# A change to a kernel

A Trainium2 kernel in raw Bass. Each change is traced through the code before it is run; then its result is given, and at the end why.

## The inputs

From the reference program:

~~~python
D_MODEL = 1024
BATCH = 1
SEQ = 2048
DEPTH = 1
CHUNK = 64
RET_HEADS = 4
RET_DK = 128
RET_DV = 128
GDN_HEADS = 4
GDN_DK = 128
GDN_DV = 128
CONV_WIDTH = 4
D_FF = 4 * D_MODEL
ROPE_BASE = 10000.0
NORM_EPS = 1e-6
RET_QK_W = RET_HEADS * RET_DK
RET_W = RET_HEADS * RET_DV
GDN_QK_W = GDN_HEADS * GDN_DK
GDN_W = GDN_HEADS * GDN_DV
MIX_W = RET_W + GDN_W
CONV_CH = 2 * GDN_QK_W + GDN_W
D_IN = 2 * RET_QK_W + 2 * RET_W + 2 * GDN_QK_W + 2 * GDN_W + 2 * GDN_HEADS
N_MOD = 6
kernel_name = "hybrid_retention_gdn_adaln_block"
_drawn_inputs = setup_inputs
def setup_inputs(seed: int = 0) -> dict:
    key = jax.random.key(seed)
    ks = jax.random.split(key, 20)
    f32 = jnp.float32
    nrm = lambda k, shape, s: jax.random.normal(k, shape, f32) * s
    dt = jnp.exp(jax.random.uniform(ks[7], (DEPTH, GDN_HEADS), f32, np.log(1e-3), np.log(1e-1)))
    return {
        "x": nrm(ks[0], (BATCH, SEQ, D_MODEL), 1.0),
        "c": nrm(ks[1], (BATCH, D_MODEL), 1.0),
        "ada_w": nrm(ks[2], (DEPTH, D_MODEL, N_MOD * D_MODEL), 0.5 * D_MODEL ** -0.5),
        "ada_b": nrm(ks[3], (DEPTH, N_MOD * D_MODEL), 0.02),
        "norm_mix_w": 1.0 + nrm(ks[4], (DEPTH, D_MODEL), 0.02),
        "w_in": nrm(ks[5], (DEPTH, D_MODEL, D_IN), D_MODEL ** -0.5),
        "conv_w": nrm(ks[6], (DEPTH, CONV_WIDTH, CONV_CH), CONV_WIDTH ** -0.5),
        "a_log": jnp.log(jax.random.uniform(ks[8], (DEPTH, GDN_HEADS), f32, 1.0, 16.0)),
        "dt_bias": dt + jnp.log(-jnp.expm1(-dt)),
        "ret_norm_w": 1.0 + nrm(ks[9], (DEPTH, RET_W), 0.02),
        "gdn_norm_w": 1.0 + nrm(ks[10], (DEPTH, GDN_DV), 0.02),
        "w_out": nrm(ks[11], (DEPTH, MIX_W, D_MODEL), MIX_W ** -0.5),
        "norm_mlp_w": 1.0 + nrm(ks[12], (DEPTH, D_MODEL), 0.02),
        "w_ff1": nrm(ks[13], (DEPTH, D_MODEL, D_FF), D_MODEL ** -0.5),
        "w_ff2": nrm(ks[14], (DEPTH, D_FF, D_MODEL), D_FF ** -0.5),
        "norm_final_w": 1.0 + nrm(ks[15], (D_MODEL,), 0.02),
    }
def setup_inputs(seed=0):
    import zlib
    import numpy as np
    out = dict(_drawn_inputs(seed))
    spreads = {}
    factors = {'norm_mix_w': 8.0,
     'a_log': 2.884,
     'ret_norm_w': 28.47,
     'gdn_norm_w': 27.304,
     'norm_mlp_w': 21.592,
     'norm_final_w': 7.884}
    for name, (base, spread) in spreads.items():
        noise = np.random.default_rng([zlib.crc32(name.encode()), seed]).standard_normal(out[name].shape)
        drawn = base * np.exp(spread * noise) if base else spread * noise
        out[name] = __import__('jax').numpy.asarray(drawn.astype(out[name].dtype))
    for name, factor in factors.items():
        out[name] = (out[name] * factor).astype(out[name].dtype)
    return out
~~~

## The kernel

This version passes the check below. Parts that the changes do not touch are left out, as marked.

~~~python
from contextlib import ExitStack
import numpy as np
import concourse.bass as bass
from concourse import mybir
ACT = mybir.ActivationFunctionType
ALU = mybir.AluOpType
AX = mybir.AxisListType
F32 = mybir.dt.float32
F32R = mybir.dt.float32r
P = 128
D = 1024
SEQ = 2048
NT = 512
NB = SEQ // NT
KT = D // P
HEADS = 4
UNITS = NB * HEADS
SUB = NT // P
CHUNK = 64
FF = 4 * D
EPS = 1e-6
DK = 128
TAPS = 4
HIST = TAPS - 1
UNIT = 8
GK, GQ, GV, RK, RQ, RV, RG, GZ = range(UNIT)
FFG = 4
NG = FF // P // FFG
NRAW = 2
HALVES = 4
STAGES = 3
SLOTS = 64
PAR_MASK = 32
PAR = PAR_MASK + P
(C_RETW, C_GDNW, C_QDEC, C_KDEC, C_SDEC) = range(12, 17)
GSTEPS = 21
RING = 4
PROJ, OUT, FF1, FF2 = range(4)
def dense_plan():
    def proj(n, i):
        return (PROJ, n, i, 0)
    def even(count):
        return [(s + 1) * count // SLOTS - s * count // SLOTS for s in range(SLOTS)]
    def ff(b, g):
        return [(FF1, b, g, i) for i in range(FFG)], [(FF2, b, g, i) for i in range(FFG)]
# ... lines 46 to 115 left out
TILES, WINDOWS = dense_plan()
TILE_AT = {t: g for g, t in enumerate(TILES)}
def steps(n, s):
    first, per = WINDOWS[n]
    at = first + sum(per[:s])
    return range(at, at + per[s])
def weight_index(tile):
    kind, b, x, y = tile
    if kind == PROJ:
        return b % HEADS * UNIT + x
    if kind == OUT:
        return HEADS * UNIT + x
    return HEADS * UNIT + KT + 2 * FFG * x + (FFG if kind == FF2 else 0) + y
HIDDEN_AFTER = {}
# ... lines 130 to 136 left out
GROUP_OF, TAKEN = [], []
# ... lines 138 to 151 left out
NORMS = [("h", 0), ("h", 1), ("m", 0), ("h", 2), ("f", 0), ("m", 1), ("h", 3), ("f", 1), ("m", 2), ("m", 3), ("f", 2),
         ("f", 3)]
ADA_SLOTS = ((20, 21, 25, 29, 35, 37, 38, 41),) + ((6, 10, 11, 15, 21, 25, 26, 29),) * 3
ADA_PARTS = 4 * KT
ADA_AFTER = ((8, 8, 9, 10, 11, 11, 11, 11),) + ((5, 6, 6, 7, 8, 9, 9, 10),) * 3
PER_WINDOW = 12
NORM_M = {34: (0, 1), 35: (2, 3), 36: (4,), 37: (5,), 38: (6, 7)}
NORM = {x: i for i, x in enumerate(NORMS)}
SPLIT = {x: i for i, x in enumerate(x for x in NORMS if x[0] != "f")}
KEPT = {x: i + 2 for i, x in enumerate(x for x in NORMS[1:] if x[0] != "m")}
RING_AT = {}
# ... lines 163 to 169 left out
RING_USES = sorted(RING_AT, key=RING_AT.get)
def ring_free(at):
    kind, b, j = RING_USES[at]
    if kind == "sq":
        return "sq_ready", KT * NORM["h", b] + j + 1
    if kind == "xn":
        return "xn_ready", KT * SPLIT["h", b] + j + 1
    return "ms_lo", (2 * HEADS - 1) * b + j + 1
SEMAPHORES = """
# ... lines 179 to 197 left out
def build(nc, xT, w_all, w_gate, ada_w, c_col, ada_b, norms, par, masks, cos, sin, gate_par, out):
    ctx = ExitStack()
    with ctx:
        def sb(name, shape, dt=F32):
            return ctx.enter_context(nc.sbuf_tensor(name, shape, dt))
        S = {n: ctx.enter_context(nc.semaphore(n)) for n in SEMAPHORES}
        proj_kept = nc.dram_tensor("proj_kept", (HEADS * UNIT, P, NT), F32, kind="Internal").ap()
        mixed_kept = nc.dram_tensor("mixed_kept", (NB, 2 * HEADS, P, NT), F32, kind="Internal").ap()
# ... lines 206 to 210 left out
        late_ada = nc.sbuf_tensor("ada_late", [P, 4, 2 * NT], F32)
# ... lines 212 to 217 left out
        last_residual = nc.sbuf_tensor("x1_late", [P, KT, NT], F32)
        x1_late = last_residual.__enter__()
        late_hidden = nc.sbuf_tensor("hid_late", [P, 2, FFG, NT], F32R)
# ... lines 221 to 235 left out
        io = sb("io", [P, 4, NT])
        row1 = sb("row1", [P, NT])
        cs = sb("cs", [P, 2, NT])
        consts = sb("consts", [P, 4, P])
# ... lines 240 to 251 left out
        ident, ones, upper, strict = (consts[:, i, :] for i in range(4))
# ... lines 253 to 258 left out
        WF = nrm[:, 16:24]
        gpar = small[:, 24:32]
        mhalf = small[:, 240:248]
        ms, rstd = small[:, 36:40], small[:, 40:44]
# ... lines 263 to 270 left out
        acc = ctx.enter_context(nc.psum_tensor("acc", [P, 2, 512], F32))
        pm = ctx.enter_context(nc.psum_tensor("pm", [P, 6, 512], F32))
        bA, bB, bC, bD_, bE, bF = (pm[:, i, :] for i in range(6))
        block = ctx.enter_context(nc.Block())
        def sub(ap, t):
            return ap[:, t * P:(t + 1) * P]
        def by_sub(ap):
            return ap.rearrange("p (t c) -> p t c", t=SUB)
        def over_tokens(col4):
            return col4.unsqueeze(2).to_broadcast([P, SUB, P])
        def over_subs(m):
            return m.unsqueeze(1).to_broadcast([P, SUB, P])
        def par_col(n, c):
            return para[:, n % HEADS, c:c + 1]
        def decay_of(n):
            return gb[:, n // HEADS % 2, n % HEADS, 0:SUB]
        def beta_of(n):
            return gb[:, n // HEADS % 2, n % HEADS, SUB:2 * SUB]
        def grown(n, j):
            return eg[:, j, n % HEADS, :]
        def s_ret(n):
            return states[:, 0, n % HEADS, :]
        def s_gdn(n):
            return states[:, 1, n % HEADS, :]
        sqrow, dg = row1[:, :], io[:, 2, :]
        gateT = io[:, 3, :]
        RAWSEM = (S["raw0"], S["raw1"])
        RINGSEM = (S["ring0"], S["ring1"], S["ring2"], S["ring3"])
        ADASEM = (S["ada0"], S["ada1"], S["ada2"], S["ada3"])
        KEPTOUT = (S["kept_out0"], S["kept_out1"])
        LATESEM = (S["late0"], S["late1"], S["late2"], S["late3"])
        OSEM = (S["o_dma0"], S["o_dma1"], S["o_dma2"], S["o_dma3"])
        def ada_slot(k):
            return mixing[:, 4 * (k % 4):4 * (k % 4) + 4, :].rearrange("p a n -> p (a n)")
        def ada_acc(g):
            return (pr[:, 0:4, :], x1[:, 0:4, :], x1[:, 4:8, :])[g].rearrange("p a n -> p (a n)")
        def h_of(b):
            return hT if b else mT
        def split_count(hn, j):
            return KT * (hn - 1) + j + 1
        def used(tile):
            return 2 * TILE_AT[tile] + 2
        def hidden(b, g):
            if b == NB - 2 and g == NG - 1:
                return hT[:, :, 0:FFG, :]
            return hid_late if b == NB - 1 and g % 2 else hid
        def residual(b):
            return x1_late if b == NB - 1 else x1
        def ring_in(key):
            at = RING_AT[key]
            return RINGSEM[at % RING], 16 * (at // RING + 1), xr[:, at % RING, :]
        @block.sync
        def _(e):
            e.dma_start(ab[:, 104:112], c_col).then_inc(S["mod_par_in"], 16)
            e.dma_start(ab[:, 112:160], ada_b).then_inc(S["mod_par_in"], 16)
            e.dma_start(nrm, norms).then_inc(S["mod_par_in"], 16)
            e.dma_start(gpar, gate_par).then_inc(S["mod_par_in"], 16)
            e.dma_start(consts[:, :, :], masks[:, 0:4, :]).then_inc(S["const_in"], 16)
            e.dma_start(wg[:, :, :], w_gate).then_inc(S["const_in"], 16)
            def load(g):
                if g >= NRAW:
                    e.wait_ge(S["w_lo"], 2 * (g - NRAW) + 2)
                e.dma_start(raw[:, g % NRAW, :], w_all[weight_index(TILES[g])]).then_inc(RAWSEM[g % NRAW], 16)
            def ada_load(k):
                if k == 4:
                    e.wait_ge(S["piece_used"], 1)
                elif k > 4:
                    e.wait_ge(S["mod_used"], k - 4)
                e.dma_start(ada_slot(k), ada_w[0, k]).then_inc(ADASEM[k % 4], 16)
            def late_load(part):
                k, half = divmod(part, 2)
                if part >= 4:
                    e.wait_ge(S["ada_parts"], part - 3)
                e.dma_start(ada_late[:, part % 4, :], ada_w[1 + k // KT, k % KT, :, half * 2 * NT:(half + 1) * 2 * NT]).then_inc(
                    LATESEM[part % 4], 16)
            e.dma_start(x1[:, :, :], xT[0]).then_inc(S["x1_in"], 16)
            for k in range(KT):
                ada_load(k)
            load(0)
            load(1)
            e.dma_start(para[:, :, :], par).then_inc(S["par_in"], 16)
            e.dma_start(lmask[:, :, :], masks[:, 4:5 + STAGES, :]).then_inc(S["lmask_in"], 16)
            e.dma_start(cs[:, 0, :], cos[0]).then_inc(S["cs_in"], 16)
            e.dma_start(cs[:, 1, :], sin[0]).then_inc(S["cs_in"], 16)
            for part in range(4):
                late_load(part)
            for g in range(NRAW, len(TILES)):
                load(g)
                for part in range(4, ADA_PARTS):
                    window, i = divmod(part - 4, KT)
                    if g == UNIT + PER_WINDOW * window + ADA_AFTER[window][i]:
                        late_load(part)
        @block.tensor
        def _(e):
# ... lines 365 to 409 left out
            def column_sums(n, bank):
                e.wait_ge(S["sq_added"], (KT - 1) * (n + 1))
                for t in range(SUB):
                    m = e.matmul(bank[:, 2 * t:2 * t + 2], sub(sqrow, t), ones[:, 0:2], start=True, stop=True)
                m.then_inc(S["colsum_ready"], 1)
            def row_everywhere(n, bank):
                e.wait_ge(S["diag_ready"], n + 1)
                e.matmul(bank, ones, dg, start=True, stop=True).then_inc(S["row_ready"], 1)
            def gate_rows(b, bank):
                if b:
                    e.wait_ge(S["h_lo"], split_count(SPLIT["h", b], KT - 1))
                x = h_of(b)
                for k in range(KT):
                    e.matmul(bank[0:16, :], wgs[:, 0, k, :], x[:, 0, k, :], start=k == 0, stop=False)
                    m = e.matmul(bank[0:16, :], wgs[:, 1, k, :], x[:, 1, k, :], start=False, stop=k == KT - 1)
                m.then_inc(S["gate_rows"], 1)
            def gate_columns(m, bank):
                e.wait_ge(S["gate_copied"], m + 1)
                turn(bank, gateT).then_inc(S["gate_out"], 1)
            def four(bank, lhs, rhs):
                for t in range(SUB):
                    m = e.matmul(sub(bank, t), sub(lhs, t), sub(rhs, t), start=True, stop=True)
                return m
            def turn(bank, x):
                for t in range(SUB):
                    m = e.transpose(sub(bank, t), sub(x, t), ident)
                return m
            def mix(n, s):
# ... lines 438 to 518 left out
                if s == 36:
                    e.wait_ge(S["ro_steps"], 6 * n + 6)
                    turn(bC, orr).then_inc(S["ro_t"], 1)
                if s in range(46, 62, 4):
                    t = (s - 46) // 4
                    if t == 0:
                        e.wait_ge(S["u_next"], n + 1)
                    e.wait_ge(S["g_state"], SUB * n + t)
                    e.matmul(sub(bB, t), sub(yk, t), s_gdn(n), start=True, stop=True).then_inc(S["ks_out"], 1)
                    e.matmul(sub(bF, t), sub(yq, t), s_gdn(n), start=True, stop=True)
                if s in range(47, 63, 4):
                    t = (s - 47) // 4
                    e.wait_ge(S["r_ready"], SUB * n + t + 1)
                    e.matmul(sub(bE, t), sub(U, t), rv_[:, 0, :], start=True, stop=True).then_inc(S["tr_out"], 1)
                if s in range(49, 65, 4):
                    t = (s - 49) // 4
                    e.wait_ge(S["vnew_ready"], SUB * n + t + 1)
                    if t == 0:
# ... lines 537 to 539 left out
                        if u == 3 and n + 1 < UNITS:
                            e.wait_ge(S["gate_steps"], GSTEPS * (n // HEADS + 1) + 4)
                    e.matmul(sub(bD_, t), sub(knat, t), rv_[:, 1, :], start=True, stop=True).then_inc(S["upd_out"], 1)
                    e.matmul(sub(bA, t), sub(attn, t), rv_[:, 1, :], start=True, stop=True).then_inc(S["o2_out"], 1)
            def turned_out(n):
                e.wait_ge(S["go_steps"], 6 * n + 6)
                turn(bE, og).then_inc(S["go_t"], 1)
            def mod_columns(g, bank):
                if g:
                    e.wait_ge(S["ada_parts"], 2 * KT * g)
                else:
                    e.wait_ge(S["mod_used"], KT - 1)
                for j in range(16):
                    at = 2 * (16 * g + j)
                    m = e.matmul(bank[:, at:at + 2], ada_acc(g)[:, j * P:(j + 1) * P], ones[:, 0:2], start=True, stop=True)
                m.then_inc(S["mod_cols"], 1)
            def first_piece(bank):
                e.wait_ge(S["ada0"], 16)
                e.wait_ge(S["silu_v"], 4)
                for j in range(16):
                    m = e.matmul(bank[:, 2 * j:2 * j + 2], ada_slot(0)[:, j * P:(j + 1) * P], scol[:, 0:2], start=True,
                                 stop=True)
                m.then_inc(S["piece_used"], 1)
# ... lines 563 to 601 left out
                            row_everywhere(NORM["m", b - 1], bD_)
                    if u == 2 and b and b + 1 < NB:
                        if s == 40:
                            e.wait_ge(S["mix_r"], n + 1)
                            column_sums(NORM["h", b + 1], bC)
                        if s == 44:
                            row_everywhere(NORM["h", b + 1], bC)
                    if u == 3 and b + 1 < NB:
                        if s == 29:
                            e.wait_ge(S["ro_steps"], 6 * n + 2)
                            gate_rows(b + 1, bD_)
                        if s == 31:
                            gate_columns(b + 1, bD_)
                        if b == 0 and s == 42:
                            e.wait_ge(S["mix_r"], n + 1)
                            mod_columns(1, bC)
                        if b == 0 and s == 44:
                            mod_columns(2, bC)
            column_sums(NORM["f", NB - 1], bC)
            row_everywhere(NORM["f", NB - 1], bC)
        @block.scalar
        def _(e):
            def hi(local):
                tile = local // 2
                e.wait_ge(RAWSEM[tile % NRAW], 16 * (tile // NRAW + 1))
                if local >= HALVES:
                    e.wait_ge(S["w_used"], local - HALVES + 1)
                e.activation(w2[:, 0, local % HALVES, :], raw[:, tile % NRAW, local % 2 * NT:(local % 2 + 1) * NT],
                             ACT.Copy).then_inc(S["w_hi"], 1)
            def square(n, j, x):
                kind, b = NORMS[n]
                if j == 0 and n == 1:
                    e.wait_ge(S["h0_even"], KT // 2)
                    e.wait_ge(S["h0_odd"], KT // 2)
                if j == 0 and n:
                    e.wait_ge(S["colsum_ready"], n)
                    before, at = NORMS[n - 1]
                    if before == "f":
                        e.wait_ge(S["o_ready"], KT * (at + 1))
                    else:
                        e.wait_ge(S["xn_ready"], KT * (SPLIT[before, at] + 1))
                if j == 1 and n and NORMS[n - 1][0] == "f":
                    for q in OSEM:
                        e.wait_ge(q, 32 * (NORMS[n - 1][1] + 1))
                if j >= 3:
                    e.wait_ge(S["sq_added"], (KT - 1) * n + j - 2)
                dst = sqrow if j == 0 else io[:, j % 2, :]
                e.activation(dst, x, ACT.Square).then_inc(S["sq_ready"], 1)
            def modulated(hn, dst, A, B, j):
                e.wait_ge(S["xn_ready"], KT * hn + j + 1)
                if j >= 2:
                    e.wait_ge(S["h_lo"], split_count(hn, j - 2))
                e.activation(io[:, 2 + j % 2, :], io[:, j % 2, :], ACT.Identity, scale=A[:, j:j + 1],
                             bias=B[:, j:j + 1]).then_inc(S["hf_ready"], 1)
                e.wait_ge(S["hf_ready"], KT * hn + j + 1)
                e.activation(dst[:, 0, j, :], io[:, 2 + j % 2, :], ACT.Copy).then_inc(S["h_hi"], 1)
            def next_h(b, j):
                if j == 0 and b > 1:
                    e.wait_ge(S["w_used"], used((PROJ, HEADS * b - 1, UNIT - 1, 0)))
                modulated(SPLIT["h", b], hT, A1, B1, j)
            def h_for_mlp(b, j):
                if j == 0:
                    e.wait_ge(S["w_used"], used((OUT, b, KT - 1, 0)))
                if j == 0 and b == 0:
                    e.wait_ge(S["mod_ready"], 2)
                modulated(SPLIT["m", b], mT, A2, B2, j)
            def gate_exps(m):
                e.wait_ge(S["gate_steps"], GSTEPS * m + 5)
                e.activation(gu, gu, ACT.Exp, scale=-1.0).then_inc(S["gate_exp"], 1)
                e.activation(gbt, gbt, ACT.Exp, scale=-1.0).then_inc(S["gate_exp"], 1)
            def proj_free(n, i):
                if i < 3:
                    e.wait_ge(S["conv_steps"], 12 * n)
                elif i == RK or i == RQ:
                    e.wait_ge(S["rot_cos_k"] if i == RK else S["rot_cos_q"], n)
                    e.wait_ge(S["swap_k"] if i == RK else S["swap_q"], 2 * n)
                elif i == RV:
                    e.wait_ge(S["rt_out"], n)
                else:
                    e.wait_ge(S["y_rg"] if i == RG else S["y_gz"], n)
            def evac(g):
                _, n, i, _ = TILES[g]
                e.wait_ge(S["w_used"], 2 * g + 2)
                if n:
                    proj_free(n, i)
                dst = pg[:, i, HIST:HIST + NT] if i < 3 else pr[:, i - 3, :]
                e.activation(dst, acc[:, GROUP_OF[g] % 2, :], ACT.Copy).then_inc(S["proj_evac"], 1)
            def hidden_high(b, g, i):
                f = NG * FFG * b + FFG * g + i
# ... lines 691 to 694 left out
                elif i == 0 and b == NB - 1 and g == 0:
                    e.wait_ge(S["w_used"], used((FF2, b - 1, NG - 2, FFG - 1)))
                elif i == 0 and b == NB - 2 and g == NG - 1:
                    e.wait_ge(S["w_used"], used((PROJ, UNITS - 1, UNIT - 1, 0)))
                elif i == 0 and b == 0 and g == 0:
                    e.wait_ge(S["ada_parts"], ADA_PARTS)
                elif i == 0 and b < NB - 1:
                    e.wait_ge(S["w_used"], used((FF2, b, g - 1, FFG - 1) if g else (FF2, b - 1, NG - 1, FFG - 1)))
                e.wait_ge(S["ff1_evac"], f + 1)
                e.activation(hidden(b, g)[:, 0, i, :], ffs[:, i % 2, :], ACT.Copy).then_inc(S["hid_hi"], 1)
            def keep(g):
                _, n, i, _ = TILES[g]
                at = UNIT * (n - HEADS) + i
                e.wait_ge(S["w_used"], 2 * g + 2)
                if at >= 2:
                    e.wait_ge(KEPTOUT[at % 2], 16 * (at // 2))
                e.activation(ffs[:, at % 2, :], acc[:, GROUP_OF[g] % 2, :], ACT.Copy).then_inc(S["kept_evac"], 1)
            def kept_store(n, i):
                at = UNIT * (n - HEADS) + i
                e.wait_ge(S["kept_evac"], at + 1)
                e.dma_start(proj_kept[at], ffs[:, at % 2, :]).then_inc(KEPTOUT[at % 2], 16)
            def kept_load(n, i):
                at = UNIT * (n - HEADS) + i
                e.wait_ge(KEPTOUT[at % 2], 16 * (at // 2 + 1))
                proj_free(n, i)
                dst = pg[:, i, HIST:HIST + NT] if i < 3 else pr[:, i - 3, :]
                e.dma_start(dst, proj_kept[at]).then_inc(S["kept_in"], 16)
# ... lines 722 to 745 left out
            def ring_load(kind, b, j):
                key = (kind, b, j)
                at = RING_AT[key]
                if at >= RING:
                    name, count = ring_free(at - RING)
                    e.wait_ge(S[name], count)
                sem, _, dst = ring_in(key)
                if kind == "mix":
                    n = HEADS * b + j % HEADS
                    if j < HEADS:
                        e.wait_ge(S["mr_kept"], 16 * (n + 1))
                    else:
                        e.wait_ge(S["mg_kept"], 16 * ((HEADS - 1) * b + j - HEADS + 1))
                    e.dma_start(dst, mixed_kept[b, j]).then_inc(sem, 16)
                else:
                    e.dma_start(dst, xT[b, :, j, :]).then_inc(sem, 16)
            def mixed_high(b, j):
                if j == 0 and b:
                    e.wait_ge(S["w_used"], used((FF1, b - 1, NG - 1, FFG - 1)))
                elif j == 0:
                    e.wait_ge(S["w_used"], used((PROJ, HEADS - 1, UNIT - 1, 0)))
                sem, count, x = ring_in(("mix", b, j))
                e.wait_ge(sem, count)
                e.activation(mT[:, 0, j, :], x, ACT.Copy).then_inc(S["ms_hi"], 1)
# ... lines 770 to 839 left out
            def gdn_square(m):
                e.wait_ge(S["go_steps"], 6 * m + 2)
                e.activation(Dm, og, ACT.Square).then_inc(S["gsq"], 1)
# ... lines 843 to 847 left out
            e.activation(wgs[:, 1, :, 0:8], wg[:, :, :], ACT.Copy).then_inc(S["wg_split"], 1)
            e.activation(wgs[:, 1, :, 8:16], wg[:, :, :], ACT.Copy, scale=0.0).then_inc(S["wg_split"], 1)
            e.wait_ge(S["x1_in"], 16)
            for j in range(KT):
                square(0, j, x1[:, j, :])
            e.wait_ge(S["row_ready"], 1)
            e.activation(row1[:, :], bA, ACT.Copy).then_inc(S["row_kept"], 1)
            for h in range(3):
                hi(h)
            e.wait_ge(S["mod_ready"], 1)
            for j in range(KT):
                if j < 4:
                    e.wait_ge(S["x0_ready"], j + 1)
                else:
                    e.wait_ge(S["xn_ready"], 2 * (j - 3))
# ... lines 863 to 887 left out
            for n in range(UNITS + 1):
                b, u = n // HEADS, n % HEADS
                for s in range(SLOTS):
# ... lines 891 to 902 left out
                    if n == UNITS and 41 <= s < 41 + KT:
                        if s == 41:
                            e.wait_ge(S["ff2_evac"], 2 * NG * FFG * (NB - 1))
                        square(NORM["f", b - 2], s - 41, x1[:, s - 41, :])
                    put = s - 47 if n == UNITS else s
                    if u == 0 and b >= 2 and put in (8, 10, 11):
                        for j in {8: (0, 1, 2, 3), 10: (4, 5), 11: (6, 7)}[put]:
                            e.wait_ge(S["o_ready"], KT * (b - 2) + j + 1)
                            e.dma_start(out[b - 2, :, j, :], io[:, j % 4, :]).then_inc(OSEM[j % 4], 16)
                            if j == 3 and n < UNITS:
                                e.dma_start(x1[:, 0:4, :], xT[b - 1, :, 0:4, :]).then_inc(S["x1_lo_in"], 16)
# ... lines 914 to 948 left out
                    if u == 3:
                        if s == 0 and b + 1 < NB:
                            e.wait_ge(S["rot_q"], HEADS * (b + 1))
                            e.dma_start(cs[:, 0, :], cos[b + 1]).then_inc(S["cs_in"], 16)
                            e.dma_start(cs[:, 1, :], sin[b + 1]).then_inc(S["cs_in"], 16)
                        if s == 33 and b + 1 < NB:
                            gate_exps(b + 1)
                        if b == 0 and s == 50:
                            e.wait_ge(S["mod_cols"], 3)
                            e.dma_start(x1[:, :, :], xT[0]).then_inc(S["x1_in"], 16)
                        if 44 <= s < 48:
                            ring_load("mix", b, s - 44)
                        if 54 <= s < 58:
                            mixed_high(b, s - 54)
                        if 57 <= s < 60:
                            ring_load("mix", b, s - 53)
                        if 61 <= s:
                            mixed_high(b, s - 57)
            for j in range(KT):
                e.wait_ge(S["o_ready"], KT * (NB - 1) + j + 1)
                e.dma_start(out[NB - 1, :, j, :], io[:, j % 4, :]).then_inc(OSEM[j % 4], 16)
            for q in OSEM:
                e.wait_ge(q, 32 * NB)
        @block.vector
        def _(e):
            one = 1.0
            def scaled_sums(n, bank):
                e.wait_ge(S["colsum_ready"], n + 1)
                e.tensor_scalar(ms, bank[:, 0:2 * SUB:2], 1.0 / D, EPS, ALU.mult, ALU.add).then_inc(S["ms_ready"], 1)
            def diagonal(n):
                e.wait_ge(S["rstd_ready"], n + 1)
                e.tensor_tensor(by_sub(dg), over_subs(ident), over_tokens(rstd), ALU.mult).then_inc(S["diag_ready"], 1)
            def add_square(n, j):
                e.wait_ge(S["sq_ready"], KT * n + j + 1)
                if j > 1:
                    e.wait_ge(S["sq_added"], (KT - 1) * n + j - 1)
                e.tensor_tensor(sqrow, sqrow, io[:, j % 2, :], ALU.add).then_inc(S["sq_added"], 1)
            def normed(hn, row, j, x):
                if j >= 2:
                    e.wait_ge(S["hf_ready"], KT * hn + j - 1)
                e.tensor_tensor(io[:, j % 2, :], x, row, ALU.mult).then_inc(S["xn_ready"], 1)
            def next_normed(b, j):
                if j == 0:
                    e.wait_ge(S["row_kept"], KEPT["h", b])
                sem, count, x = ring_in(("xn", b, j))
                e.wait_ge(sem, count)
                normed(SPLIT["h", b], row1[:, :], j, x)
            def keep_row(n, bank):
                e.wait_ge(S["row_ready"], n + 1)
                e.tensor_copy(row1[:, :], bank).then_inc(S["row_kept"], 1)
            def out_tile(b, j):
                row = bC if b == NB - 1 else row1[:, :]
                if j == 0 and b == NB - 1:
                    e.wait_ge(S["row_ready"], NORM["f", b] + 1)
                elif j == 0:
                    e.wait_ge(S["row_kept"], KEPT["f", b])
                if j >= 4:
                    e.wait_ge(OSEM[j % 4], 16 * (2 * b + 1))
                e.scalar_tensor_tensor(out=io[:, j % 4, :], in0=residual(b)[:, j, :], scalar=WF[:, j:j + 1], in1=row,
                                       op0=ALU.mult, op1=ALU.mult).then_inc(S["o_ready"], 1)
            def ht(x16):
                return x16.rearrange("p (h t) -> p h t", t=SUB)
            def gates_copy(m, bank):
                e.wait_ge(S["gate_rows"], m + 1)
                e.tensor_scalar(gateT[0:16, :], bank[0:16, :], one, None, ALU.mult).then_inc(S["gate_copied"], 1)
            def gates(m, k, bank):
                if k == 0:
                    e.wait_ge(S["gate_out"], m + 1)
                else:
                    e.wait_ge(S["gate_steps"], GSTEPS * m + k)
                raw8, low8 = (bank.rearrange("p (t c) -> p c t", c=P)[:, i:i + 8, :] for i in (0, 8))
                step = None
                if k == 0:
                    step = e.tensor_tensor(ht(gx), raw8[:, 0:4, :], gpar[:, 4:8].unsqueeze(2).to_broadcast([P, 4, SUB]),
                                           ALU.add)
                if k == 1:
                    step = e.tensor_tensor(ht(gx), low8[:, 0:4, :], ht(gx), ALU.add)
                if k == 2:
                    step = e.tensor_copy(ht(gbt), raw8[:, 4:8, :])
                if k == 3:
                    step = e.tensor_tensor(ht(gbt), low8[:, 4:8, :], ht(gbt), ALU.add)
                if k == 4:
                    step = e.scalar_tensor_tensor(out=gu, in0=gx, scalar=-1.0, in1=gx, op0=ALU.mult, op1=ALU.max)
                if k == 5:
                    e.wait_ge(S["gate_exp"], 2 * m + 2)
                    step = e.tensor_scalar(gbt, gbt, one, None, ALU.add)
                if k == 6:
                    step = e.reciprocal(gb[:, m % 2, :, SUB:2 * SUB], ht(gbt))
                if k == 7:
                    step = e.tensor_scalar(gz_, gu, 2.0, None, ALU.add)
                if k == 8:
                    step = e.reciprocal(gz_, gz_)
                if k == 9:
                    step = e.tensor_tensor(gz_, gz_, gu, ALU.mult)
                if k == 10:
                    step = e.tensor_tensor(gp, gz_, gz_, ALU.mult)
                if k == 11:
                    step = e.tensor_scalar(gq_, gp, 1.0 / 15, None, ALU.mult)
                if 12 <= k < 18:
                    step = e.scalar_tensor_tensor(out=gq_, in0=gq_, scalar=1.0 / (13, 11, 9, 7, 5, 3)[k - 12], in1=gp,
                                                  op0=ALU.add, op1=ALU.mult)
                if k == 18:
                    step = e.scalar_tensor_tensor(out=gq_, in0=gq_, scalar=one, in1=gz_, op0=ALU.add, op1=ALU.mult)
                if k == 19:
                    step = e.tensor_scalar(gq_, gq_, 2.0, None, ALU.mult)
                if k == 20:
                    step = e.scalar_tensor_tensor(out=gq_, in0=gx, scalar=0.0, in1=gq_, op0=ALU.max, op1=ALU.add)
                if k == GSTEPS:
                    e.tensor_tensor(gb[:, m % 2, :, 0:SUB], ht(gq_), negA.unsqueeze(2).to_broadcast([P, 4, SUB]),
                                    ALU.mult).then_inc(S["gates_done"], 1)
                else:
                    step.then_inc(S["gate_steps"], 1)
            def conv(m, order, i, taps):
                y = conv_at[i]
                cw = para[:, m % HEADS, TAPS * i:TAPS * i + TAPS]
                for j in taps:
                    if j == 0:
                        e.tensor_tensor(y, pg[:, i, 0:NT], cw[:, 0:1].to_broadcast([P, NT]),
                                        ALU.mult).then_inc(S["conv_steps"], 1)
                    else:
                        e.wait_ge(S["conv_steps"], 12 * m + TAPS * order + j)
                        e.scalar_tensor_tensor(out=y, in0=pg[:, i, j:j + NT], scalar=cw[:, j:j + 1],
                                               in1=y, op0=ALU.mult, op1=ALU.add).then_inc(S["conv_steps"], 1)
# ... lines 1072 to 1099 left out
            def twice_silu(tanh, n, y, t, x, done):
                e.wait_ge(tanh, n + 1)
                e.scalar_tensor_tensor(out=y, in0=t, scalar=one, in1=x, op0=ALU.add, op1=ALU.mult).then_inc(done, 1)
            def rotate(n, i, swap, cos_, done):
                e.wait_ge(swap, 2 * n + 2)
                e.tensor_tensor(swp, swp, cs[:, 1, :], ALU.mult).then_inc(S["rot_sin"], 1)
                e.wait_ge(S["rot_sin"], 2 * n + i + 1)
                e.wait_ge(cos_, n + 1)
                e.tensor_tensor(rot[:, i, :], rot[:, i, :], swp, ALU.add).then_inc(done, 1)
            def mix(n, s):
# ... lines 1110 to 1174 left out
                if s == 28:
                    e.tensor_scalar(orr, bC, par_col(n, C_QDEC), None, ALU.mult).then_inc(S["ro_steps"], 1)
                    e.wait_ge(S["ro_steps"], 6 * n + 1)
                    e.tensor_tensor(orr, orr, bD_, ALU.add).then_inc(S["ro_steps"], 1)
# ... lines 1179 to 1185 left out
                if s == 32:
                    e.wait_ge(S["rsq"], n + 1)
                    e.tensor_reduce(rva, by_sub(th), AX.X, ALU.add).then_inc(S["own_steps"], 1)
                    e.wait_ge(S["own_steps"], 3 * n + 2)
                    e.tensor_scalar(rva, rva, 4.0 / P, 4 * EPS, ALU.mult, ALU.add).then_inc(S["ro_steps"], 1)
                if s == 34:
                    e.wait_ge(S["rpow"], n + 1)
# ... lines 1193 to 1197 left out
                if s in range(46, 62, 4):
# ... lines 1199 to 1204 left out
                    e.scalar_tensor_tensor(out=rv_[:, 0, :], in0=sub(bB, t), scalar=negc[:, n % HEADS, t:t + 1],
                                           in1=sub(vnat, t), op0=ALU.mult, op1=ALU.add).then_inc(S["r_ready"], 1)
                if s in range(49, 65, 4):
                    t = (s - 49) // 4
                    e.wait_ge(S["upd_out"], SUB * n + t + 1)
                    e.wait_ge(S["g_state"], SUB * n + t)
                    e.scalar_tensor_tensor(out=s_gdn(n), in0=s_gdn(n), scalar=grown(n, 2)[:, t:t + 1],
                                           in1=sub(bD_, t), op0=ALU.mult, op1=ALU.add).then_inc(S["g_state"], 1)
            def tail(m, s):
                if s == 0:
                    e.wait_ge(S["o2_out"], SUB * m + SUB)
                    e.tensor_tensor(by_sub(og), by_sub(bF), over_tokens(grown(m, 0)), ALU.mult).then_inc(S["go_steps"], 1)
                    e.wait_ge(S["go_steps"], 6 * m + 1)
                    e.tensor_tensor(og, og, bA, ALU.add).then_inc(S["go_steps"], 1)
                    e.wait_ge(S["nq_ready"], m + 1)
                    e.tensor_tensor(gtm, nq, nq, ALU.mult).then_inc(S["own_steps"], 1)
                if s == 1:
# ... lines 1222 to 1226 left out
                    e.wait_ge(S["go_steps"], 6 * m + 4)
                    e.tensor_scalar(gtm, gtm, 4.0 / (P * DK), 4 * EPS, ALU.mult, ALU.add).then_inc(S["gvar"], 1)
                if s == 2:
                    e.wait_ge(S["gpow"], m + 1)
# ... lines 1231 to 1249 left out
            def dense(d):
                g, k = divmod(d, KT)
                kind, b, i, y = TILES[g]
                if kind == OUT and k == KT - 1:
# ... lines 1254 to 1259 left out
                    e.wait_ge(S["w_used"], 2 * g + 2)
                    e.scalar_tensor_tensor(out=residual(b)[:, i, :], in0=acc[:, GROUP_OF[g] % 2, :], scalar=GA[:, i:i + 1],
                                           in1=residual(b)[:, i, :], op0=ALU.mult, op1=ALU.add).then_inc(S["out_evac"], 1)
                    if i >= 2:
                        add_square(NORM["m", b], i - 1)
                if kind == FF1 and k == KT - 1:
                    f = NG * FFG * b + FFG * i + y
                    e.wait_ge(S["w_used"], 2 * g + 2)
                    if f >= 2:
                        e.wait_ge(S["hid_lo"], f - 1)
                    else:
                        e.wait_ge(KEPTOUT[f], 16 * (HEADS * UNIT // 2))
                    e.wait_ge(S["ff1_relu"], f + 1)
                    e.scalar_tensor_tensor(out=ffs[:, y % 2, :], in0=acc[:, GROUP_OF[g] % 2, :], scalar=0.0, in1=ffr[:, :],
                                           op0=ALU.max, op1=ALU.mult).then_inc(S["ff1_evac"], 1)
                if kind == FF2 and k % 4 == 3:
                    o = 2 * y + k // 4
                    f = 2 * NG * FFG * b + 2 * FFG * i + o
                    e.wait_ge(S["w_used"], 2 * g + k // 4 + 1)
                    if i:
                        e.wait_ge(S["ff2_evac"], f - 2 * FFG + 1)
                    else:
                        e.wait_ge(S["out_evac"], KT * (b + 1))
                    e.scalar_tensor_tensor(out=residual(b)[:, o, :], in0=acc[:, (GROUP_OF[g] + k // 4) % 2, :],
                                           scalar=GM[:, o:o + 1], in1=residual(b)[:, o, :], op0=ALU.mult,
                                           op1=ALU.add).then_inc(S["ff2_evac"], 1)
                    if i == NG - 1 and o >= 2 and b != NB - 2:
                        add_square(NORM["f", b], o - 1)
            e.memset(mhalf, -0.5).then_inc(S["host_consts"], 1)
            e.memset(states[:, :, :, :], 0.0).then_inc(S["host_consts"], 1)
            e.memset(hist[:, :, :], 0.0).then_inc(S["host_consts"], 1)
            e.wait_ge(S["silu_c"], 2)
            e.wait_ge(S["mod_par_in"], 64)
            e.tensor_scalar(negA, negA, -1.0, None, ALU.mult).then_inc(S["silu_v"], 1)
            e.tensor_scalar(scol, scol, one, None, ALU.add).then_inc(S["silu_v"], 1)
            e.wait_ge(S["silu_v"], 2)
            e.reciprocal(scol, scol).then_inc(S["silu_v"], 1)
            e.wait_ge(S["silu_v"], 3)
            e.tensor_tensor(scol, scol, ccol, ALU.mult).then_inc(S["silu_v"], 1)
            e.wait_ge(S["silu_v"], 4)
            def ada_sum(part):
                k, half = divmod(part, 2)
                g, j = 1 + k // KT, k % KT
                acc_half = ada_acc(g)[:, half * 2 * NT:(half + 1) * 2 * NT]
                e.wait_ge(LATESEM[part % 4], 16 * (part // 4 + 1))
                if j == 0:
                    ins = e.tensor_scalar(acc_half, ada_late[:, part % 4, :], scol[:, 0:1], None, ALU.mult)
                else:
                    e.wait_ge(S["ada_parts"], part - 1)
                    ins = e.scalar_tensor_tensor(out=acc_half, in0=ada_late[:, part % 4, :], scalar=scol[:, j:j + 1],
                                                 in1=acc_half, op0=ALU.mult, op1=ALU.add)
                ins.then_inc(S["ada_parts"], 1)
            def first_sum(k):
                e.wait_ge(ADASEM[k % 4], 16 * (k // 4 + 1))
                if k == 1:
                    ins = e.tensor_scalar(ada_acc(0), ada_slot(1), scol[:, 1:2], None, ALU.mult)
                else:
                    e.wait_ge(S["mod_used"], k - 1)
                    ins = e.scalar_tensor_tensor(out=ada_acc(0), in0=ada_slot(k), scalar=scol[:, k:k + 1], in1=ada_acc(0),
                                                 op0=ALU.mult, op1=ALU.add)
                ins.then_inc(S["mod_used"], 1)
            def late_mods():
                e.wait_ge(S["mod_cols"], 3)
                e.tensor_tensor(mod[:, 16:48], bC[:, 32:96:2], adab[:, 16:48], ALU.add).then_inc(S["mod_steps"], 1)
                e.wait_ge(S["mod_steps"], 4)
                e.scalar_tensor_tensor(out=A2, in0=mod[:, 32:40], scalar=one, in1=nrm[:, 8:16], op0=ALU.add,
                                       op1=ALU.mult).then_inc(S["mod_steps"], 1)
                e.wait_ge(S["mod_steps"], 5)
                e.sem_inc(S["mod_ready"], 1)
# ... lines 1329 to 1332 left out
            for k in range(1, KT):
# ... lines 1334 to 1341 left out
                if k == 5:
                    diagonal(0)
            e.wait_ge(S["row_kept"], 1)
            for j in range(4, KT):
                e.tensor_tensor(x1[:, j, :], x1[:, j, :], bA, ALU.mult).then_inc(S["xn_ready"], 2)
            e.wait_ge(S["mod_cols"], 1)
            e.wait_ge(S["mod_steps"], 1)
            e.tensor_tensor(mod[:, 0:16], bC[:, 0:32:2], adab[:, 0:16], ALU.add).then_inc(S["mod_steps"], 1)
            e.wait_ge(S["mod_steps"], 2)
            e.scalar_tensor_tensor(out=A1, in0=mod[:, 8:16], scalar=one, in1=nrm[:, 0:8], op0=ALU.add,
                                   op1=ALU.mult).then_inc(S["mod_steps"], 1)
            e.wait_ge(S["mod_steps"], 3)
            e.sem_inc(S["mod_ready"], 1)
            e.wait_ge(S["x0_ready"], 4)
            e.wait_ge(S["xn_ready"], KT)
            for j in range(KT):
# ... lines 1358 to 1392 left out
            for n in range(UNITS + 1):
                b, u = n // HEADS, n % HEADS
                for s in range(SLOTS):
# ... lines 1396 to 1423 left out
                    if u == 0 and b >= 1:
# ... lines 1425 to 1431 left out
                        if s == 34:
                            e.wait_ge(S["row_ready"], m + 1)
                        for j in NORM_M.get(s, ()):
                            normed(SPLIT["m", b - 1], bD_, j, residual(b - 1)[:, j, :])
# ... lines 1436 to 1438 left out
                            add_square(h, (s - 12) // 3)
                        if s == 40:
                            scaled_sums(h, bC)
                        if s == 42:
                            diagonal(h)
                        if s == 44:
                            keep_row(h, bC)
                        if 45 <= s < 45 + 2 * KT and s % 2:
                            next_normed(b + 1, (s - 45) // 2)
                    if u == 3 and b + 1 < NB:
                        if b == 0 and s == SLOTS - 1:
                            late_mods()
                        if s == 30:
                            gates_copy(b + 1, bD_)
                        if 31 <= s <= 41:
                            gates(b + 1, 2 * (s - 31), bD_)
                            gates(b + 1, 2 * (s - 31) + 1, bD_)
            f = NORM["f", NB - 1]
            add_square(f, KT - 1)
            scaled_sums(f, bC)
            diagonal(f)
            for j in range(KT):
                out_tile(NB - 1, j)
        @block.gpsimd
        def _(e):
            def lo(local):
                tile = local // 2
                e.wait_ge(S["w_hi"], local + 1)
                e.tensor_tensor(w2[:, 1, local % HALVES, :], raw[:, tile % NRAW, local % 2 * NT:(local % 2 + 1) * NT],
                                w2[:, 0, local % HALVES, :].bitcast(F32), ALU.subtract).then_inc(S["w_lo"], 1)
            def rms_power(n):
                e.wait_ge(S["ms_ready"], n + 1)
                e.tensor_tensor(rstd, ms, mhalf[:, 0:4], ALU.pow).then_inc(S["rstd_ready"], 1)
            def low_part(hn, dst, j):
                e.wait_ge(S["h_hi"], KT * hn + j + 1)
                e.tensor_tensor(dst[:, 1, j, :], io[:, 2 + j % 2, :], dst[:, 0, j, :].bitcast(F32),
                                ALU.subtract).then_inc(S["h_lo"], 1)
            def hidden_low(b, g, i):
                e.wait_ge(S["hid_hi"], NG * FFG * b + FFG * g + i + 1)
                e.tensor_tensor(hidden(b, g)[:, 1, i, :], ffs[:, i % 2, :], hidden(b, g)[:, 0, i, :].bitcast(F32),
                                ALU.subtract).then_inc(S["hid_lo"], 1)
            def mixed_low(b, j):
                e.wait_ge(S["ms_hi"], (2 * HEADS - 1) * b + j + 1)
                e.tensor_tensor(mT[:, 1, j, :], ring_in(("mix", b, j))[2], mT[:, 0, j, :].bitcast(F32),
                                ALU.subtract).then_inc(S["ms_lo"], 1)
            def dense(d):
                g, k = divmod(d, KT)
                if k % 4 == 0 and 2 * g + k // 4 + 3 < 2 * len(TILES):
                    lo(2 * g + k // 4 + 3)
                if k == 3:
                    for hidden_tile in HIDDEN_AFTER.get(g - 1, ()):
                        hidden_low(*hidden_tile)
# ... lines 1491 to 1527 left out
            def gdn_power(m):
                e.wait_ge(S["gvar"], m + 1)
                e.tensor_tensor(grs, gtm, mhalf[:, 0:4], ALU.pow).then_inc(S["gpow"], 1)
            e.wait_ge(S["host_consts"], 3)
            rms_power(0)
            e.wait_ge(S["row_kept"], 1)
            for j in range(4):
                e.tensor_tensor(x1[:, j, :], x1[:, j, :], row1[:, :], ALU.mult).then_inc(S["x0_ready"], 1)
            for h in range(3):
                lo(h)
# ... lines 1538 to 1568 left out
                    if n == 0 and s < 6:
                        low_part(SPLIT["h", 1], hT, 2 + s)
                    if u == 0 and b >= 1:
                        if s == 31:
                            rms_power(NORM["m", b - 1])
                        for j in NORM_M.get(s, ()):
                            low_part(SPLIT["m", b - 1], mT, j)
                    if u == 2 and b and b + 1 < NB:
                        if s == 41:
                            rms_power(NORM["h", b + 1])
                        if 46 <= s < 46 + 2 * KT and s % 2 == 0:
                            low_part(SPLIT["h", b + 1], hT, (s - 46) // 2)
                    if u == 3:
                        if 54 <= s < 58:
                            mixed_low(b, s - 54)
                        if 61 <= s:
                            mixed_low(b, s - 57)
            rms_power(NORM["f", NB - 1])
def constants():
    r = np.arange(P)
    f = np.float32
    masks = np.zeros((P, 5 + STAGES, P), f)
    masks[:, 0] = np.eye(P)
    masks[:, 1] = 1.0
    masks[:, 2] = r[:, None] <= r[None, :]
    masks[:, 3] = r[:, None] > r[None, :]
    for l in range(1 + 2 * STAGES):
        m = 1 << l
        masks[:, 4 + (l + 1) // 2] += ((r[:, None] // (2 * m) == r[None, :] // (2 * m))
                           & (r[:, None] // m % 2 == 0) & (r[None, :] // m % 2 == 1))
    inv = (10000.0 ** (-np.arange(0, DK, 2, dtype=f) / f(DK))).astype(f)
    ang = (np.arange(SEQ, dtype=f)[:, None] * inv[None, :]).astype(f).astype(np.float64)
    cos, sin = np.cos(ang).T, np.sin(ang).T
    cos = np.concatenate([cos, cos]).astype(f).reshape(P, NB, NT).transpose(1, 0, 2)
    sin = np.concatenate([-sin, sin]).astype(f).reshape(P, NB, NT).transpose(1, 0, 2)
    par = np.zeros((P, HEADS, PAR), f)
    s, c = r[:, None], r[None, :]
    for h in range(HEADS):
        lg = np.log(1.0 - 2.0 ** (-5.0 - h))
        scale = DK ** -0.5
        par[:, h, C_QDEC] = np.exp(lg * (r + 1))
        par[:, h, C_KDEC] = np.exp(lg * (P - 1 - r)) * scale
        par[:, h, C_SDEC] = np.exp(lg * P)
        seen = (s // CHUNK) <= (c // CHUNK)
        par[:, h, PAR_MASK:] = np.where(seen, np.exp(lg * np.abs(c - s)), 0.0) * scale
    return masks, np.ascontiguousarray(cos), np.ascontiguousarray(sin), par
# ... lines 1615 to 1617 left out
    def cols(v):
        return v.reshape(-1, P).T
    def tile(w):
        return w.reshape(KT, P, P).transpose(1, 0, 2).reshape(P, KT * P)
# ... lines 1622 to 1658 left out
def kernel(**inputs):
# ... lines 1660 to 1664 left out
    for name, a in laid.items():
        a = np.ascontiguousarray(a)
        arrays[f"in_{name}"] = a
        args.append(nc.dram_tensor(f"in_{name}", a.shape, mybir.dt.from_np(a.dtype), kind="ExternalInput").ap())
    out = nc.dram_tensor("out_0", (NB, P, KT, NT), F32, kind="ExternalOutput").ap()
# ... lines 1670 to 1674 left out
~~~

## The check

Each version is built for the chip and then run in the instruction-level simulator with its race detector on. The run must end, and the outputs must be finite and agree with the reference within bounds. A version can fail by a data race, a semaphore race, a deadlock, NaN or inf, wrong values, a read of memory that it has not written, or a refusal by the build. The simulator fills memory that was never written with NaN and refuses most reads of bytes that still belong to an earlier tile. The race detector takes semaphore waits and drains, with what follows from them, as order. Queue order serves between TensorE's matmuls and transposes, except in the row-tile case below; on another engine it does not order a compute instruction's write after an earlier compute instruction's read, whatever the distance. It also counts as data races, when nothing orders them, two engines on one PSUM bank and 32-partition quadrant, reads included; two matmuls from different row tiles of one tiling mode into one bank and quadrant; and two Pool instructions in which different Q7 cores both read or both write the same 16 partitions, the cores being counted from each operand's start partition. A wait on an engine's compute instruction covers its earlier compute instructions. Most reads of SBUF or PSUM bytes last written under another tensor's name are refused, padding included.

## Change 1, to the kernel above

~~~diff
--- before.py
+++ after.py
@@ -617,8 +617,17 @@
                             mod_columns(1, bC)
                         if b == 0 and s == 44:
                             mod_columns(2, bC)
-            column_sums(NORM["f", NB - 1], bC)
-            row_everywhere(NORM["f", NB - 1], bC)
+            f = NORM["f", NB - 1]
+            for _ in range(2):
+                e.matmul(bE, ones, consts[:, :, :].rearrange("p a c -> p (a c)"), start=True, stop=True)
+            e.wait_ge(S["sq_added"], (KT - 1) * f + KT - 2)
+            for t in range(SUB):
+                e.matmul(bC[:, 2 * t:2 * t + 2], sub(sqrow, t), ones[:, 0:2], start=True, stop=True)
+            e.wait_ge(S["sq_ready"], KT * (f + 1))
+            for t in range(SUB):
+                m = e.matmul(bC[:, 8 + 2 * t:10 + 2 * t], sub(io[:, (KT - 1) % 2, :], t), ones[:, 0:2], start=True, stop=True)
+            m.then_inc(S["colsum_ready"], 1)
+            row_everywhere(f, bC)
         @block.scalar
         def _(e):
             def hi(local):
@@ -964,8 +973,16 @@
                             ring_load("mix", b, s - 53)
                         if 61 <= s:
                             mixed_high(b, s - 57)
+            for j in (3, 7):
+                x = residual(NB - 1)[:, j, :]
+                e.activation(x, x, ACT.Copy, scale=WF[:, j:j + 1]).then_inc(S["sq_ready"], 1)
+            e.wait_ge(S["row_ready"], NORM["f", NB - 1] + 1)
+            e.activation(row1[:, :], bC, ACT.Copy).then_inc(S["row_kept"], 1)
             for j in range(KT):
-                e.wait_ge(S["o_ready"], KT * (NB - 1) + j + 1)
+                if j % 4 == 3:
+                    e.wait_ge(S["x0_ready"], 4 + j // 4 + 1)
+                else:
+                    e.wait_ge(S["o_ready"], KT * (NB - 1) + j + 1 - j // 4)
                 e.dma_start(out[NB - 1, :, j, :], io[:, j % 4, :]).then_inc(OSEM[j % 4], 16)
             for q in OSEM:
                 e.wait_ge(q, 32 * NB)
@@ -1275,6 +1292,9 @@
                 if kind == FF2 and k % 4 == 3:
                     o = 2 * y + k // 4
                     f = 2 * NG * FFG * b + 2 * FFG * i + o
+                    last = b == NB - 1 and i == NG - 1 and o == KT - 1
+                    if last:
+                        add_square(NORM["f", b], o - 1)
                     e.wait_ge(S["w_used"], 2 * g + k // 4 + 1)
                     if i:
                         e.wait_ge(S["ff2_evac"], f - 2 * FFG + 1)
@@ -1283,7 +1303,7 @@
                     e.scalar_tensor_tensor(out=residual(b)[:, o, :], in0=acc[:, (GROUP_OF[g] + k // 4) % 2, :],
                                            scalar=GM[:, o:o + 1], in1=residual(b)[:, o, :], op0=ALU.mult,
                                            op1=ALU.add).then_inc(S["ff2_evac"], 1)
-                    if i == NG - 1 and o >= 2 and b != NB - 2:
+                    if i == NG - 1 and o >= 2 and b != NB - 2 and not last:
                         add_square(NORM["f", b], o - 1)
             e.memset(mhalf, -0.5).then_inc(S["host_consts"], 1)
             e.memset(states[:, :, :, :], 0.0).then_inc(S["host_consts"], 1)
@@ -1454,11 +1474,15 @@
                             gates(b + 1, 2 * (s - 31), bD_)
                             gates(b + 1, 2 * (s - 31) + 1, bD_)
             f = NORM["f", NB - 1]
-            add_square(f, KT - 1)
-            scaled_sums(f, bC)
+            e.wait_ge(S["colsum_ready"], f + 1)
+            e.tensor_scalar(ms, bC[:, 0:2 * SUB:2], 1.0 / D, EPS, ALU.mult, ALU.add).then_inc(S["ms_ready"], 1)
+            e.wait_ge(S["ms_ready"], f + 1)
+            e.scalar_tensor_tensor(out=ms, in0=bC[:, 8:8 + 2 * SUB:2], scalar=1.0 / D, in1=ms, op0=ALU.mult,
+                                   op1=ALU.add).then_inc(S["ms_ready"], 1)
             diagonal(f)
             for j in range(KT):
-                out_tile(NB - 1, j)
+                if j % 4 != 3:
+                    out_tile(NB - 1, j)
         @block.gpsimd
         def _(e):
             def lo(local):
@@ -1467,7 +1491,7 @@
                 e.tensor_tensor(w2[:, 1, local % HALVES, :], raw[:, tile % NRAW, local % 2 * NT:(local % 2 + 1) * NT],
                                 w2[:, 0, local % HALVES, :].bitcast(F32), ALU.subtract).then_inc(S["w_lo"], 1)
             def rms_power(n):
-                e.wait_ge(S["ms_ready"], n + 1)
+                e.wait_ge(S["ms_ready"], n + 2 if n == NORM["f", NB - 1] else n + 1)
                 e.tensor_tensor(rstd, ms, mhalf[:, 0:4], ALU.pow).then_inc(S["rstd_ready"], 1)
             def low_part(hn, dst, j):
                 e.wait_ge(S["h_hi"], KT * hn + j + 1)
@@ -1584,6 +1608,12 @@
                         if 61 <= s:
                             mixed_low(b, s - 57)
             rms_power(NORM["f", NB - 1])
+            e.wait_ge(S["row_kept"], KEPT["f", NB - 1])
+            for j in (3, 7):
+                e.wait_ge(S["sq_ready"], KT * len(NORMS) + j // 4 + 1)
+                if j == 7:
+                    e.wait_ge(OSEM[3], 16 * (2 * NB - 1))
+                e.tensor_tensor(io[:, 3, :], residual(NB - 1)[:, j, :], row1[:, :], ALU.mult).then_inc(S["x0_ready"], 1)
 def constants():
     r = np.arange(P)
     f = np.float32
~~~

### Trace

1. Hunks in order.
- PE tail: two matmuls into `bE`; column sums split into `bC[:, 0:8]` (from `sqrow`) and `bC[:, 8:16]` (from `io[:, 1, :]`); waits on `sq_added`, `sq_ready`; increments `colsum_ready`.
- ACT tail: in-place scale of `x1_late[:, 3]` and `[:, 7]` (increments `sq_ready`); copy of `bC` to `row1` (`row_kept`); new store waits on `x0_ready`, `o_ready`.
- DVE `dense`: for the last FF2 tile `add_square(f, 6)` moves ahead of the evacuation.
- DVE tail: `add_square(f, 7)` removed; `ms` in two steps (`ms_ready` +2); `out_tile` skips j = 3, 7.
- Pool `rms_power`: waits n + 2 for the last norm.
- Pool tail: writes `io[:, 3]` from `x1_late` and `row1`; waits `row_kept`, `sq_ready`, `OSEM[3]`; increments `x0_ready`.

2. Constants. `NORMS` has 12 entries, f = `NORM["f", 3]` = 11, KT = 8. `KEPT` runs over h1, h2, f0, h3, f1, f2, f3 with values 2 to 8, so `KEPT["f", 3]` = 8. Before the change `row_kept` ends at 7: one from the prologue, six from h1 to f2. `sq_ready` ends at 96. `sq_added` ended at 84 and now ends at 83.

3. PE waits. `sq_added >= 77 + 6 = 83` is met by `add_square(11, 6)`, the last read-modify-write of `sqrow`. `sq_ready >= 96` is square j = 7, whose destination is `io[:, 7 % 2]` = `io[:, 1]`. Both counts are reachable. ACT's square j waits `sq_added >= 77 + j - 2`, so j = 7 needs 82 (add 5, the previous reader of `io[:, 1]`), unaffected by the removal.

4. Does the moved `add_square(11, 6)` deadlock? It waits `sq_ready >= 95` (square 6) and `sq_added >= 82`. Square 6 needs evacuation o = 6, issued earlier on DVE, and `sq_added >= 81`. The original order had this add after evacuation 7, so square 6 did not depend on an add later than 5. The ACT call sites of `square` for f3 are left out. On printed lines no cycle forms.

5. Matmuls into `bE`. Operands: `ones` [128, 128] and `consts` flattened to 4 × 128 = 512 fp32 columns, one bank, DMA-written at the start. Last other user of `bE`: the reader of `turned_out(15)` (`go_t`), in left-out lines. These matmuls follow, in PE order, the FF2 matmuls of block 3, which depend through OUT on the mixed output of unit 15, made from that read. The order follows from waits.

6. Writes into `bC` under the new waits. The earlier use of `bC` is a preceding norm's row, copied by `keep_row`. `sq_added >= 83` is a DVE compute instruction later than any such DVE read, and a wait on an engine's compute instruction covers its earlier compute instructions. The `start=True` matmuls clear bits only; each column pair is written once, so columns 0..7 survive the writes to 8..15.

7. `ms`. DVE waits `colsum_ready >= 12`, reads columns 0, 2, 4, 6, increments `ms_ready` to 12, waits 12, adds columns 8, 10, 12, 14 scaled by 1/D, reaching 13. One PSUM input per instruction. Pool waits 11 + 2 = 13. `diagonal` waits `rstd_ready >= 12` and writes `dg`; PE's `row_everywhere` waits `diag_ready >= 12`, after both DVE reads of `bC`. The sum equals the old one.

8. In-place scale on ACT: `e.activation(x, x, ACT.Copy, scale=WF[:, j:j + 1])`, no wait before it. The earlier accesses of `x1_late[:, 7]`: DVE's evacuation write, then ACT's `square(11, 7)` read. That square is the last ACT work that can be identified before the tail, since it needs the final evacuation. The new instruction writes the bytes that the square read, on the same engine. The check states that off TensorE queue order does not order a write after an earlier read at any distance. An order would need an ACT wait that follows from `sq_ready >= 96`.
- Printed waits in `square` for j = 7: `sq_added >= 82` only, before the read.
- No wait is printed between the loop's end and the new activation.
- No chain from square 7 could return earlier than `colsum_ready` 12, and ACT waits on its consequence (`row_ready` 12) only after both scales.
For j = 3: square 6 waited `sq_added >= 81`, i.e. add 4, which waited `sq_ready >= 93`, covering square 3 (count 92); that write is ordered. For j = 7 nothing printed orders the write after the read: a write-after-read race on `x1_late[:, 7, :]`, present on every schedule.

9. `sq_ready` increments 97 and 98 come from ACT in order after 96; PE's wait at 96 is met by square 7. Pool waits 96 + 0 + 1 = 97 and 98, matching j = 3 and 7.

10. ACT copy of `bC` into `row1`. ACT waits `row_ready >= 12` and reads all of `bC`, 128 partitions. DVE's `out_tile(3, 0)` has `row = bC if b == NB - 1`, waits `row_ready >= 12` and reads the same bank. Is either ordered after the other? DVE does not wait `row_kept` for b = 3 (the `elif` is skipped). ACT's copy precedes its first `o_ready` wait. Two engines read one bank and quadrant with no order. The Trainium skill, "PSUM — Partial Sum Buffer", states that a ScalarE read with a VectorE read on one bank × quadrant collides, and the check counts it as a data race. This is certain.

11. The `row1` write itself: `sqrow` is `row1`, last read by PE's column sums, covered by `row_ready` 12. `row_kept` goes 7 to 8, and Pool waits 8.

12. Pool write to `io[:, 3]`. For j = 3: the earlier store of block 2 from `io[:, 3]` is covered by `square(11, 1)`, which waits each `OSEM >= 32 * 3 = 96`, and `sq_ready` 97 follows it. For j = 7: `OSEM[3] >= 112`, the store of j = 3. `x0_ready` goes 4 to 5 to 6; ACT waits 5 and 6. All operands are SBUF starting at partition 0.

13. Store waits. DVE emits j = 0, 1, 2, 4, 5, 6 giving `o_ready` 25 to 30. ACT waits 24 + j + 1 − j // 4: 25, 26, 27, then 28, 29, 30. DVE's j = 4 waits `OSEM[0] >= 16 * 7 = 112`, the store of j = 0, issued before ACT blocks on `x0_ready` 5. DVE's write to `io[:, 1]` follows PE's read through `row_ready`; `io[:, 2]` = `dg` likewise. Final `OSEM >= 128` holds with two stores each.

14. Build legality: Copy with a per-partition `scale` pointer is new among the printed lines; whether the builder accepts it for Copy, the Trainium skill does not say beyond ACTIVATE taking a pointer scale. The verdict does not rest on it.

15. Weighing. No count mismatch or cycle appears. First met is step 8, the unordered in-place write of `x1_late[:, 7]` after square 7, subject to left-out ACT lines. Second is step 10, ACT and DVE reading `bC` together, fully printed and certain. Both are data races, so the forecast is failure by data race.

Verdict before the run: it fails with a data race (chance of passing: 3 in 100).

### Result

The version failed with a data race.

~~~text
PsumBankConflict: PSUM bank conflict (core 0): Activation READ(pm) and the earlier DVE READ(pm) both use PSUM bank 4, partitions 0-31, and nothing orders them: the earlier instruction is DVE instruction #1985 and engine Activation is only synchronized with DVE instructions through #1982.
Prior Instruction I-26552 : DVE TensorScalarPtr out=[dt.float32@io_set+1024:[[2048, 128], [1, 512]]] in=[dt.float32@x1_late_set+1024:[[4096, 128], [1, 512]], dt.float32@small_set+18:[[256, 128], [1, 1]], dt.float32@pm_set+1024:[[3072, 128], [1, 512]]] op0=AluOpType.mult reverse0=False op1=AluOpType.mult reverse1=False apply_transpose=False is_tensor_scalar_addr=False is_scalar_tensor_tensor=True is_tensor_tensor_scan=False negate_second_output=False  update:S[o_ready]++1
Current Instruction I-21516 : ACT Activation wait:S[row_ready]>=12 out=[dt.float32@row1_set:[[512, 128], [1, 512]]] in=[dt.float32@pm_set+1024:[[3072, 128], [1, 512]], 0, 1, 0] func=ActivationFunctionType.Copy  update:S[row_kept]++1
  Fil
~~~

## Trying a fix

Step 10 found it: ACT's copy of `bC` (bank 4, `row_ready` 12) and DVE #1985, an `out_tile` reading `bC`, are unordered; ACT knows DVE through #1982. DVE must read `row1` after `row_kept` 8. Step 8's read-then-write of `x1_late[:, 7, :]` needs `sq_ready` 96.

~~~diff
--- before.py
+++ after.py
@@ -974,4 +974,5 @@
                         if 61 <= s:
                             mixed_high(b, s - 57)
+            e.wait_ge(S["sq_ready"], KT * len(NORMS))
             for j in (3, 7):
                 x = residual(NB - 1)[:, j, :]
@@ -1015,8 +1016,6 @@
                 e.tensor_copy(row1[:, :], bank).then_inc(S["row_kept"], 1)
             def out_tile(b, j):
-                row = bC if b == NB - 1 else row1[:, :]
-                if j == 0 and b == NB - 1:
-                    e.wait_ge(S["row_ready"], NORM["f", b] + 1)
-                elif j == 0:
+                row = row1[:, :]
+                if j == 0:
                     e.wait_ge(S["row_kept"], KEPT["f", b])
                 if j >= 4:
~~~

ACT is left as the only reader of `bC` after the row matmul; DVE and Pool both read `row1` behind `row_kept` 8. ACT's copy waits only for `row_ready` 12, so no cycle forms, and `io[:, 1]` and `io[:, 2]` stay protected through that chain. The new `sq_ready` wait of 96 is met by the squares already issued. The remaining risk lies in the left-out ACT call sites and in an SBUF race that the bank message hid. Chance of passing: 88 in 100.

The patched version passed the check.

The run confirms that the reported fault is gone; the patched version was not run on a chip. Reading `row1` behind `row_kept` cures it, giving up DVE's direct read of `bC` beside ACT's copy. "DVE must read `row1`" is too strong: ordered reads or a second bank would do. "Step 8's read-then-write ... needs `sq_ready` 96" was guessed without the left-out ACT lines; that wait was not tested alone.

## Why change 1 failed

The rule comes from the check and from the Trainium skill, "PSUM — Partial Sum Buffer": two engines on one bank and quadrant collide, reads included. Before the change DVE was the only reader of `bC` in this tail, so a wait on the PE's row was enough. A chip would be harmed when the reads overlap: the same page measures a collision error and wrong data for a ScalarE read against a VectorE read (not run here).

The trace in hindsight. Step 10 named the reported conflict, with `out_tile(3, 0)` where the message has j = 2, and decided it. Step 15 ranked it second, behind step 8: "First met is step 8" is not borne out; the `bC` conflict is what the run reports. Step 8's "write-after-read race on `x1_late[:, 7, :]`, present on every schedule" is not shown: the failing run reached the copy, which follows both in-place scales in ACT order, and reported no race at them. The printed lines do not show whether anything orders them, and the patched version adds a wait there, so its pass does not decide. Step 15's "Both are data races" falls with it: only step 10's is shown. Steps 4, 5, 6 and 8 leaned on left-out lines. Step 14's doubt is settled: Copy with a pointer `scale` builds. Step 5's `bE` matmuls stand in the patched version without a reported conflict.

To carry over. When a change gives a PSUM bank a reader on a second engine, check whether some wait orders one reader after the other; that each waits for the writer gives no such order. Two reads of one bank and quadrant by different engines need an order between them, or separate banks or quadrants.
